# A change to a kernel

A Trainium2 kernel in raw Bass. Each change is traced through the code before it is run; then its result is given, and at the end why.

## The inputs

From the reference program:

~~~python
D_MODEL = 1024
BATCH = 1
SEQ = 512
DEPTH = 1
GRID_W = 64
CTX_LEN = 256
NA_HEADS = 8
NA_HEAD_DIM = 64
NA_WIDTH = NA_HEADS * NA_HEAD_DIM
NA_KH = 8
NA_KW = 16
NA_QB_W = 16
NA_KB_W = NA_QB_W + NA_KW
NA_NCB = GRID_W // NA_QB_W
HG_HEADS = 4
HG_DK = 128
HG_WIDTH = HG_HEADS * HG_DK
HG_CHUNK = 64
MIX_WIDTH = NA_WIDTH + HG_WIDTH
IN_COLS = 3 * NA_WIDTH + 5 * HG_WIDTH
PEER_HEADS = 8
PEER_NKEYS = 128
PEER_EXPERTS = PEER_NKEYS * PEER_NKEYS
PEER_TOPK = 16
PEER_DQ = 256
PEER_BLOCK = 128
N_MOD = 6
EPS = 1e-6
SB_HEADS = 8
SB_HEAD_DIM = 64
SB_WIDTH = SB_HEADS * SB_HEAD_DIM
MLA_HEADS = 8
MLA_NOPE_DIM = 64
MLA_ROPE_DIM = 32
MLA_V_DIM = 64
MLA_Q_RANK = 384
MLA_KV_RANK = 256
MLA_WIDTH = MLA_HEADS * MLA_V_DIM
MLA_QK_DIM = MLA_NOPE_DIM + MLA_ROPE_DIM
Q_BLOCK = 128
ROPE_BASE = 10000.0
SPLITS = (SB_WIDTH, SB_WIDTH, SB_WIDTH, SB_WIDTH,
          MLA_Q_RANK, MLA_KV_RANK, MLA_ROPE_DIM, MLA_WIDTH,
          D_MODEL, D_MODEL)
IN_WIDTH = int(sum(SPLITS))
def setup_inputs(seed=0):
    out = dict(first_inputs(seed))
    for name, value in second_inputs(seed + 1).items():
        if name != "x":
            out[name + "_2"] = value
    return out
def setup_inputs(seed=0):
    import zlib
    import numpy as np
    out = dict(_drawn_inputs(seed))
    spreads = {}
    factors = {'ctx': 2.833,
     'b_mod': 5.407,
     'norm1': 5.118,
     'norm2': 3.796,
     'na_rpb': 8.0,
     'hg_lb': 5.201,
     'hg_norm': 6.613,
     'b_ada_2': 8.0,
     'norm_gain_2': 8.0,
     'q_norm_gain_2': 8.0,
     'w_uq_2': 6.682,
     'kv_norm_gain_2': 8.0,
     'w_ukv_2': 3.224,
     'w_branch_b_2': 3.332,
     'final_norm_gain_2': 2.773}
    for name, (base, spread) in spreads.items():
        noise = np.random.default_rng([zlib.crc32(name.encode()), seed]).standard_normal(out[name].shape)
        drawn = base * np.exp(spread * noise) if base else spread * noise
        out[name] = jnp.asarray(drawn.astype(out[name].dtype))
    for name, factor in factors.items():
        out[name] = (out[name] * factor).astype(out[name].dtype)
    return out
~~~

## The kernel

This version passes the check below. Parts that the changes do not touch are left out, as marked.

~~~python
from contextlib import ExitStack
import numpy as np
import concourse.bass as bass
from concourse import mybir
F32 = mybir.dt.float32
F32R = mybir.dt.float32r
U32 = mybir.dt.uint32
I32 = mybir.dt.int32
ALU = mybir.AluOpType
ACT = mybir.ActivationFunctionType
AX = mybir.AxisListType
P = 128
D = 1024
T = 512
C = 256
KT = D // P
# ... lines 17 to 19 left out
HG = 4
EPS = 1e-6
NEG = -1e30
LOWEST = -3e38
NKEYS, TOPK, PH = 128, 16, 8
CHUNK = 512
SLOTS = 2
# ... lines 27 to 38 left out
def col(k, name, a=0, b=None):
    start, count = COL[name]
    return k.cols[:, start + a:start + (count if b is None else b)]
class Kernel:
    def __init__(self, nc, dram, out):
        self.nc, self.dram, self.out = nc, dram, out
# ... lines 45 to 47 left out
        self.chunk, self.mm, self.kind, self.dest, self.N, self.out = chunk, mm, kind, dest, N, out
        self.act, self.dve, self.after_act, self.after_dve, self.before = act, dve, after_act, after_dve, before
def chain(eng, sem, start=0):
    state = [start]
    def link(ins):
        state[0] += 1
        ins.then_inc(sem, 1)
        eng.wait_ge(sem, state[0])
        return state[0]
    link.state = state
# ... lines 58 to 87 left out
    k.at = {name: i for i, (name, _) in enumerate(s)}
    k.used = {}
    k.issued = 0
def chunk_view(k, name):
    i = k.at[name]
    _, kt, n = k.stream[i][1].shape
    return k.ring[:, i % SLOTS, 0:kt * n].rearrange("p (k n) -> p k n", k=kt)
def chunk_landed(k, eng, name):
    i = k.at[name]
    eng.wait_ge(k.ring_full[i % SLOTS], 16 * (i // SLOTS + 1))
def load_chunks(k, eng, last):
    while k.issued <= min(last, len(k.stream) - 1):
        i = k.issued
        if i >= SLOTS:
            sem, value = k.used[i - SLOTS]
# ... lines 103 to 108 stand in the diff
        def sb(name, shape, dt=F32):
            return ctx.enter_context(nc.sbuf_tensor(name, shape, dt))
        ctxT = sb("ctxT", [P, KT, C])
        hcT = sb("hcT", [P, KT, C])
        vnat = sb("vnat", [P, 4, 512])
# ... lines 114 to 120 stand in the diff
        lbt = sb("lbt", [P, 4, 8])
# ... lines 122 to 124 left out
        squared = k.sem("squared")
# ... lines 126 to 132 stand in the diff
        lbs, lb_exp = k.sem("lb_in"), k.sem("lb_exp")
# ... lines 134 to 136 left out
        def feature_job(chunk, n, tokens, kind, dest):
            w = chunk_view(k, chunk)
            src, N = (hT, T) if tokens == "x" else (hcT, C)
# ... lines 140 to 173 left out
        n_mod = 0
        mods = [f"mod{i}" for i in range(4)] + [f"mod{i}" for i in range(4, 12)] + [f"ada{i}" for i in range(6)]
# ... lines 176 to 178 left out
        block = ctx.enter_context(nc.Block())
        @block.sync
        def _(sp):
            sp.dma_start(k.cols[:], k.dram["cols"]).then_inc(load_cols, 16)
            xv = k.dram["xT"].rearrange("(k p) t -> p k t", p=P)
            for h in range(2):
                sp.dma_start(k.xT[:, 4 * h:4 * h + 4, :], xv[:, 4 * h:4 * h + 4, :]).then_inc(load_x[h], 16)
            sp.dma_start(ctxT[:], k.dram["ctxT"].rearrange("(k p) t -> p k t", p=P)).then_inc(load_c, 16)
            load_chunks(k, sp, k.at["in2"] + 1)
            sp.wait_ge(evac, v_last)
            for c in range(NCB):
                k0 = min(max(QB * c - KB // 4, 0), GW - KB)
# ... lines 191 to 197 stand in the diff
            pool.memset(k.ones[:], 1.0).then_inc(ones_ready, 1)
            pool.memset(k.zeros[:], 0.0).then_inc(consts, 1)
            pool.wait_ge(consts, 1)
            pool.affine_select(out=k.ident[:], in_=k.zeros[:, 0:P], compare_op=ALU.not_equal, fill=1.0, base=0,
                               pattern=[[-1, P]], channel_multiplier=1).then_inc(consts, 1)
        @block.vector
        def _(dve):
# ... lines 205 to 241 left out
            for j, job in enumerate(jobs):
                if job.kind == "silu":
                    n += 1
                    dve.wait_ge(evac, j + 1)
                    dve.tensor_tensor(job.dest, ps[:, j % NB, 0:job.N], sig[:, n % 2, :], ALU.mult).then_inc(gated, 1)
                if j == f_last - 1:
                    dve.wait_ge(evac, f_last)
                    for d in range(2):
                        for h in range(HG):
                            i = 4 * d + h
# ... lines 252 to 261 stand in the diff
            act.activation(sgc[:, 0:16], k.cols[:, 0:16], ACT.Sigmoid).then_inc(sg_c, 1)
            act.wait_ge(lbs, 2)
            act.activation(lbt[:, 0:2, :], lbt[:, 0:2, :], ACT.Exp).then_inc(lb_exp, 1)
# ... lines 265 to 290 left out
        def _(pe):
# ... lines 292 to 298 left out
            for t in range(KT):
# ... lines 300 to 316 stand in the diff
                if job.chunk != now:
                    now = job.chunk
                    chunk_landed(k, pe, now)
                if j >= NB:
                    pe.wait_ge(evac, j - NB + 1)
                    if jobs[j - NB].kind == "silu":
                        pe.wait_ge(gated, silu_before[j - NB])
# ... lines 324 to 331 stand in the diff
    items = [(2 * hp + s, c) for hp in range(4) for c in range(NCB) for s in range(2)]
    N = len(items)
    variant = [0, 1, 1, 2]
    with ExitStack() as ctx:
        def sb(name, shape, dt=F32):
            return ctx.enter_context(nc.sbuf_tensor(name, shape, dt))
# ... lines 338 to 340 left out
        s_sb = sb("s_sb", [P, 3, 512])
# ... lines 342 to 346 left out
        exped, recip, normed = k.sem("na_exp"), k.sem("na_recip"), k.sem("na_normed")
        turned, turned_sb, summed, stored = (k.sem("na_turned"), k.sem("na_turned_sb"), k.sem("na_pv"),
                                             k.sem("na_stored"))
        block = ctx.enter_context(nc.Block())
        @block.sync
        def _(sp):
            for r in range(ROWS):
# ... lines 354 to 359 stand in the diff
            for v, off in enumerate((16, 8, 0)):
                pool.tensor_tensor(bias[:, v].rearrange("p a h m -> p (a h) m"),
                                   toep[:, :, :, off:off + KB].rearrange("p a h m -> p (a h) m"),
                                   mask[:, v, :].unsqueeze(1).to_broadcast([P, ROWS * NH, KB]),
                                   ALU.add).then_inc(table, 1)
        @block.tensor
        def _(pe):
            def scores(i):
# ... lines 368 to 377 left out
            def turn(i):
                pe.wait_ge(normed, i + 1)
                if i >= 2:
                    pe.wait_ge(turned_sb, i - 1)
                for j in range(4):
                    last = pe.transpose(ps[:, 2 + i % 2, j * P:(j + 1) * P], s_sb[:, i % 3, j * P:(j + 1) * P],
                                        k.ident[:])
                last.then_inc(turned, 1)
            def values(i):
# ... lines 387 to 389 left out
                if i % 2 == 0 and pair >= 2:
                    pe.wait_ge(stored, pair - 1)
                a = DH * (h % 2)
                for j in range(4):
                    v = (k.vw[:, 2 * c + j, :] if j < 2 else k.vc[:, j - 2, :])[:, h * DH:(h + 1) * DH]
# ... lines 395 to 400 stand in the diff
                if 0 <= n - 2 < N:
# ... lines 402 to 407 stand in the diff
            for n in range(N + 1):
                if n < N:
                    h, c = items[n]
                    dve.wait_ge(scored, n + 1)
                    if n >= 3:
                        dve.wait_ge(turned, n - 2)
# ... lines 414 to 420 left out
                    dve.tensor_reduce(mx[:, n, 2:3], mx[:, n, 0:2], AX.X, ALU.max, negate=True).then_inc(nmax, 1)
                if n >= 1:
                    i = n - 1
                    dve.wait_ge(exped, i + 1)
                    dve.reciprocal(sums[:, i, 1:2], sums[:, i, 0:1]).then_inc(recip, 1)
# ... lines 426 to 431 stand in the diff
                if n < N:
                    act.wait_ge(nmax, n + 1)
                    act.activation(s_sb[:, n % 3, :], s_sb[:, n % 3, :], ACT.Exp, bias=mx[:, n, 2:3],
                                   accum_out=sums[:, n, 0:1]).then_inc(exped, 1)
                if 0 <= n - 2 < N:
                    i = n - 2
                    act.wait_ge(turned, i + 1)
# ... lines 439 to 448 left out
def phase_hgrn(k):
    nc, ps = k.nc, k.ps
    TILES = T // P
    LEV = 7
    with ExitStack() as ctx:
        def sb(name, shape, dt=F32):
            return ctx.enter_context(nc.sbuf_tensor(name, shape, dt))
        kk = sb("kk", [P, HG, T])
        suf = sb("suf", [P, HG, T])
        qd = sb("qd", [P, 2, HG, T])
        kd = sb("kd", [P, 2, HG, T])
        A = sb("A_diag", [P, HG * TILES, P])
# ... lines 461 to 471 left out
        kk_ready, ready, updated = k.sem("kk_ready"), k.sem("level_ready"), k.sem("level_updated")
# ... lines 473 to 476 left out
        def n_ready(d, s):
            return 19 * d + min(2 * s, 19)
        def n_mm(d, s, half=1):
            return 18 * d + (2 * s + half + 1 if s <= LEV else s + 9)
        def n_upd(d, s):
            return 17 * d + min(2 * s, 17)
        def halves(x, s, d):
            v = x.rearrange("p h t -> p (h t)").rearrange("p (n two m) -> p n two m", two=2, m=1 << (s - 1))
            return v[:, :, d, :], v[:, :, 1 - d, :]
        def totals(pre, s, d):
            m = 1 << (s - 1)
            a, b = halves(pre, s, d)
            at = 0 if d else m - 1
            return [x[:, :, at:at + 1].to_broadcast([P, HG * T // (2 * m), m]) for x in (a, b)]
        block = ctx.enter_context(nc.Block())
        @block.sync
        def _(sp):
            sp.dma_start(pred_f, k.dram["pred"].rearrange("p d s t -> p (d s t)")).then_inc(preds, 16)
        @block.gpsimd
        def _(pool):
            for d in range(2):
# ... lines 498 to 503 left out
                for s in range(1, 11):
# ... lines 505 to 520 left out
                    pre = k.fx[d]
# ... lines 522 to 533 left out
        def _(dve):
# ... lines 535 to 552 left out
            for d in range(2):
                if d:
# ... lines 555 to 560 stand in the diff
                            src = ps[:, 2 * half:2 * half + 2, :].rearrange("p b (i t) -> p (b i) t", t=P)
                            dst = A[:, 8 * half:8 * half + 8, :]
# ... lines 563 to 572 left out
                    else:
# ... lines 574 to 577 left out
# ... lines 578 to 594 stand in the diff
# ... lines 595 to 700 left out
class Norm:
# ... lines 702 to 704 left out
        (self.squared, self.summed, self.mean, self.rooted, self.inverse, self.scaled, self.done) = k.norm_sems
# ... lines 706 to 728 left out
    def act_affine(self, act):
        for t in range(self.tiles):
            act.wait_ge(self.scaled, self.t0 + t + 1)
            extra = {} if self.shift is None else {"bias": self.shift[:, t:t + 1]}
            act.activation(self.dst[:, t, :], self.dst[:, t, :], ACT.Copy if self.shift is None else ACT.Identity,
                           scale=self.gain[:, t:t + 1], **extra).then_inc(self.done, 1)
    def wait(self, eng, tiles=None):
        eng.wait_ge(self.done, self.t0 + (self.tiles if tiles is None else tiles))
def phase_route(k):
# ... lines 738 to 761 stand in the diff
        cdve = k.sem("c_dve_chain")
        out_mm, out_sb, a2_ready = k.sem("out_mm"), k.sem("out_sb"), k.sem("c_gain_ready")
        q_mm, q_sb, keys_in = k.sem("peer_q_mm"), k.sem("peer_q_sb"), k.sem("peer_keys_loaded")
        s_mm, s_ready, s_used = k.sem("peer_s_mm"), k.sem("peer_s_ready"), k.sem("peer_s_used")
# ... lines 766 to 777 stand in the diff
            load_chunks(k, sp, k.at["wq3"])
        @block.gpsimd
        def _(pool):
            pool.iota(io16[:], pattern=[[1, TOPK]], base=0, channel_multiplier=0).then_inc(io_ready, 1)
# ... lines 782 to 795 stand in the diff
            link = chain(dve, cdve)
            dve.scalar_tensor_tensor(a2[:], k.mod[:, 32:40], 1.0, col(k, "norm2"), ALU.add, ALU.mult)\
               .then_inc(a2_ready, 1)
            for n in range(KT):
                dve.wait_ge(out_mm, n + 1)
                dve.scalar_tensor_tensor(k.xT[:, n, :], ps[:, n % 4, :], k.mod[:, 16 + n:17 + n], k.xT[:, n, :],
                                         ALU.mult, ALU.add).then_inc(out_sb, 1)
# ... lines 803 to 868 stand in the diff
            norm.act_square(act)
# ... lines 870 to 890 stand in the diff
                if n % 4 == 0:
                    chunk_landed(k, pe, f"out{n // 4}")
# ... lines 893 to 898 left out
# ... lines 899 to 905 stand in the diff
                    pe.wait_ge(q_sb, n - 3)
                w = chunk_view(k, f"wq{n // 4}")
                for t in range(KT):
# ... lines 909 to 938 stand in the diff
            return ctx.enter_context(nc.sbuf_tensor(name, shape, dt))
# ... lines 940 to 946 stand in the diff
        NI = TB // G
        def turns(eng, body):
            with eng.Fori(0, T // (2 * TB)) as o:
                for half in range(2):
                    with eng.Fori(0, NI) as i:
                        body(o, half, i, o * (2 * NI) + i + half * NI)
# ... lines 953 to 975 stand in the diff
                    if j % 4 == 3:
                        last.then_inc(mixed, 1)
            turns(pe, body)
        @block.scalar
        def _(act):
            def body(o, half, i, n):
                for b in range(4):
                    act.wait_ge(mixed, n * 4 + (b + 5))
                    if b == 0:
                        act.wait_ge(wrote[half], 16 * (o + 1))
                    act.activation(gs[half][:].rearrange("p a t -> p t a")[:, bass.ds(i * G + 4 * b, 4), :],
                                   ps[:, b, :].rearrange("p (t a) -> p t a", a=NKEYS), ACT.Copy).then_inc(evac, 1)
# ... lines 988 to 1009 left out
def phase_experts(k):
    nc, ps = k.nc, k.ps
    GE = EXPERT_TILES
    NG = NKEYS // GE
    with ExitStack() as ctx:
        def sb(name, shape, dt=F32):
            return ctx.enter_context(nc.sbuf_tensor(name, shape, dt))
# ... lines 1017 to 1038 left out
        block = ctx.enter_context(nc.Block())
# ... lines 1040 to 1210 left out
    def add(self, chunk, mm, out, act=None, dve=None, after_act=False, after_dve=0, before=None):
# ... lines 1212 to 1215 left out
        return sum(x.act is not None for x in self.list[:n]), sum(x.dve is not None for x in self.list[:n])
    def run_pe(self, pe, first=0, last=None):
# ... lines 1218 to 1235 left out
    def run_act(self, act, first=0, last=None):
# ... lines 1237 to 1242 left out
    def run_dve(self, dve, first=0, last=None):
# ... lines 1244 to 1255 left out
    nc, ps = k.nc, k.ps
    hT = k.mixT
    with ExitStack() as ctx:
        def sb(name, shape, dt=F32):
            return ctx.enter_context(nc.sbuf_tensor(name, shape, dt))
# ... lines 1261 to 1269 left out
        pos_i, turns = rope_x[:, 0, :].bitcast(I32), rope_s[:, 0, :]
# ... lines 1271 to 1336 left out
        block = ctx.enter_context(nc.Block())
# ... lines 1338 to 1355 left out
        def _(sp):
            R = slice(NOPE, QKD)
            sp.dma_start(pos_i[R], k.dram["positions"].to_broadcast([ROPE, T])).then_inc(rope_in, 16)
            sp.dma_start(k.rope_cols[R], k.dram["rope_cols"]).then_inc(rope_in, 16)
            load_chunks(k, sp, k.at["ukv"] + SLOTS)
        @block.gpsimd
        def _(pool):
            pool.wait_ge(jobs.by_dve, jobs.counts(kpe_job)[1])
            pool.tensor_copy(k.mk[R], k_pe[R].unsqueeze(1).to_broadcast([ROPE, NH, T]))
# ... lines 1365 to 1405 left out
    nc, ps = k.nc, k.ps
    TT = T // P
    items = [(kind, h, i) for kind in ("stick", "soft") for h in range(NH) for i in range(TT)]
    N = len(items)
    NHD = 2 * NH
    with ExitStack() as ctx:
        def sb(name, shape, dt=F32):
            return ctx.enter_context(nc.sbuf_tensor(name, shape, dt))
# ... lines 1414 to 1421 left out
        cdve, ready = k.sem("at_dve_chain"), k.sem("at_ready")
        turned, turned_sb, summed, stored = (k.sem("at_turned"), k.sem("at_turned_sb"), k.sem("at_summed"),
                                             k.sem("at_stored"))
        block = ctx.enter_context(nc.Block())
# ... lines 1426 to 1428 left out
        def _(pool):
            for j, base in enumerate((0, 1)):
                pool.affine_select(out=cmask[:, j, :], in_=k.zeros[:, 0:P], compare_op=ALU.is_gt, fill=NEG,
                                   base=base, pattern=[[-1, P]], channel_multiplier=1).then_inc(made, 1)
# ... lines 1433 to 1535 left out
def phase_merge2(k):
    nc, ps = k.nc, k.ps
    hT = k.mixT
    with ExitStack() as ctx:
        def sb(name, shape, dt=F32):
            return ctx.enter_context(nc.sbuf_tensor(name, shape, dt))
        sg, merged = sb("gates2", [P, KT, T]), sb("merged", [P, KT, T])
        rt = sb("h_root", [P, T])
        weighed, stored = k.sem("b_weighed"), k.sem("out_stored")
# ... lines 1545 to 1577 left out
        block = ctx.enter_context(nc.Block())
        @block.sync
        def _(sp):
            load_chunks(k, sp, k.at["wo1"])
            o = k.out.rearrange("(k p) t -> p k t", p=P)
            for n in range(0, KT, 2):
                norm.wait(sp, n + 2)
                sp.dma_start(o[:, n:n + 2, :], k.mixT[:, n:n + 2, :]).then_inc(stored, 16)
            sp.wait_ge(stored, 16 * (KT // 2))
        @block.vector
        def _(dve):
            jobs.run_dve(dve)
            dve.wait_ge(jobs.by_dve, 3 * KT)
            norm.dve_scale(dve)
        @block.scalar
        def _(act):
            jobs.run_act(act)
            act.wait_ge(jobs.by_dve, 3 * KT)
            norm.act_square(act)
            norm.act_root(act)
            norm.act_affine(act)
        @block.tensor
        def _(pe):
            jobs.run_pe(pe)
            norm.pe_sum(pe)
def second_block(k, sb):
    with ExitStack() as outs:
        k.sz, k.mz = sb("sz", [P, 4, T], where=outs), sb("mz", [P, 4, T], where=outs)
        with ExitStack() as qkv:
            k.sq, k.sk, k.sv = (sb(n, [P, 4, T], where=qkv) for n in ("sq", "sk", "sv"))
            k.mq, k.mk = (sb(n, [P, NH, T], where=qkv) for n in ("mq", "mk"))
            k.mv = sb("mv", [P, 4, T], where=qkv)
            phase_project2(k)
            phase_attend2(k)
        phase_merge2(k)
def build(nc, dram, out):
    with ExitStack() as ctx:
        k = Kernel(nc=nc, dram=dram, out=out)
        def sem(name, n=None):
            if n is None:
                return ctx.enter_context(nc.semaphore(name))
            return [ctx.enter_context(nc.semaphore(f"{name}{i}")) for i in range(n)]
        def sb(name, shape, dt=F32, where=ctx):
            return where.enter_context(nc.sbuf_tensor(name, shape, dt))
        k.sem = sem
        k.norm_sems = [sem(f"norm_{x}") for x in ("squared", "summed", "mean", "rooted", "inverse", "scaled", "done")]
        k.norms, k.norm_tiles = 0, 0
        k.ps = ctx.enter_context(nc.psum_tensor("ps", [P, 8, 512], F32))
# ... lines 1626 to 1630 left out
# ... lines 1631 to 1636 stand in the diff
        with ExitStack() as hg:
# ... lines 1638 to 1643 left out
            with ExitStack() as na:
                k.qT = sb("qT", [P, 4, T], where=na)
                k.kT = sb("kT", [P, 4, T + C], where=na)
                k.vw = sb("vw", [P, 8, 512], where=na)
                k.vc = sb("vc", [P, 2, 512], where=na)
                phase_project(k)
                phase_neighbourhood(k)
            phase_hgrn(k)
        k.gates = nc.dram_tensor("gates", [NKEYS, NKEYS, T], F32, kind="Internal").ap()
        with ExitStack() as peer:
            k.selT = sb("selT", [P, 3, T], where=peer)
            k.io_int = sb("io_int", [P, P], I32, where=peer)
            k.iota = sb("iota", [P, P], where=peer)
            phase_route(k)
            phase_spread(k)
        phase_experts(k)
        second_block(k, sb)
def lay_out(inputs):
    f = {n: np.asarray(a) for n, a in inputs.items()}
    def columns(v):
# ... lines 1664 to 1696 left out
def kernel(**inputs):
# ... lines 1698 to 1701 left out
    dram = {name[3:]: nc.dram_tensor(name, a.shape, mybir.dt.from_np(a.dtype), kind="ExternalInput").ap()
# ... lines 1703 to 1707 left out
~~~

## The check

Each version is built for the chip and then run in the instruction-level simulator with its race detector on. The run must end, and the outputs must be finite and agree with the reference within bounds. A version can fail by a data race, a semaphore race, a deadlock, NaN or inf, wrong values, a read of memory that it has not written, or a refusal by the build. The simulator fills memory that was never written with NaN and refuses most reads of bytes that still belong to an earlier tile. The race detector takes semaphore waits and drains, with what follows from them, as order. Queue order serves between TensorE's matmuls and transposes, except in the row-tile case below; on another engine it does not order a compute instruction's write after an earlier compute instruction's read, whatever the distance. It also counts as data races, when nothing orders them, two engines on one PSUM bank and 32-partition quadrant, reads included; two matmuls from different row tiles of one tiling mode into one bank and quadrant; and two Pool instructions in which different Q7 cores both read or both write the same 16 partitions, the cores being counted from each operand's start partition. A wait on an engine's compute instruction covers its earlier compute instructions. Most reads of SBUF or PSUM bytes last written under another tensor's name are refused, padding included.

## Change 1, to the kernel above

~~~diff
--- before.py
+++ after.py
@@ -103,6 +103,14 @@
             eng.wait_ge(sem, value)
         eng.dma_start(chunk_view(k, k.stream[i][0]), k.stream[i][1]).then_inc(k.ring_full[i % SLOTS], 16)
         k.issued += 1
+def modulation(k, pe, name, rhs, at, width):
+    chunk_landed(k, pe, name)
+    w = chunk_view(k, name)
+    for n in range(4):
+        for t in range(KT):
+            last = pe.matmul(k.ps[:, 7, at + width * n:at + width * (n + 1)], w[:, t, n * P:(n + 1) * P],
+                             rhs[:, t, :], start=t == 0, stop=t == KT - 1)
+    last.then_inc(k.mod_done, 1)
 def phase_project(k):
     nc, ps = k.nc, k.ps
     with ExitStack() as ctx:
@@ -114,7 +122,7 @@
         rx = sb("rx", [P, T])
         rc = sb("rc", [P, C])
         sig = sb("sig", [P, 2, 512])
-        sc = sb("sc", [P, KT, 2])
+        sc = k.sc
         sgc = sb("sgc", [P, 24])
         m1 = sb("m1", [P, 16, 2])
         a1 = sb("a1", [P, 8, 2])
@@ -126,7 +134,7 @@
         summed = k.sem("a_summed")
         silu_c = k.sem("silu_c")
         sg_c = k.sem("sigmoid_c")
-        mod_done = k.sem("mod_done")
+        mod_done = k.mod_done = k.sem("mod_done")
         root_in, root_out = k.sem("a_root_in"), k.sem("a_root_out")
         scaled, modulated, affine = k.sem("h_scaled"), k.sem("h_modulated"), k.sem("mod_affine")
         proj, evac, gated = k.sem("proj_done"), k.sem("proj_evac"), k.sem("proj_gated")
@@ -191,7 +199,7 @@
                 for r in range(ROWS):
                     sp.dma_start(k.vw[KB * (r % 4):KB * (r % 4) + KB, 2 * c + r // 4, :],
                                  vnat[GW * (r % 2) + k0:GW * (r % 2) + k0 + KB, r // 2, :]).then_inc(moved, 16)
-            load_chunks(k, sp, k.at["ada5"] + SLOTS)
+            load_chunks(k, sp, k.at["in7"] + SLOTS)
             sp.wait_ge(moved, 16 * NCB * ROWS)
         @block.gpsimd
         def _(pool):
@@ -252,10 +260,6 @@
                             for f in (k.fx[d], k.fc[d]):
                                 dve.tensor_scalar(f[:, h, :], f[:, h, :], lbt[:, 1, i:i + 1], lbt[:, 0, i:i + 1],
                                                   ALU.mult, ALU.add)
-            dve.wait_ge(mod_done, n_mod)
-            link(dve.tensor_tensor(k.mod[:], ps[:, 7, 0:96].rearrange("p (j s) -> p j s", s=2)[:, :, 0],
-                                   col(k, "b_mod"), ALU.add))
-            link(dve.tensor_tensor(k.ada[:], ps[:, 7, 96:120], col(k, "b_ada_2"), ALU.add))
         @block.scalar
         def _(act):
             act.wait_ge(load_cols, 16)
@@ -300,17 +304,8 @@
                 last = pe.matmul(ps[:, 6, 0:C], k.ones[:], hcT[:, t, :], start=t == 0, stop=t == KT - 1)
             last.then_inc(summed, 1)
             pe.wait_ge(silu_c, 2)
-            def modulation(names, rhs, first, width):
-                for i, name in enumerate(names):
-                    chunk_landed(k, pe, name)
-                    w = chunk_view(k, name)
-                    for n in range(4):
-                        at = first + width * (4 * i + n)
-                        for t in range(KT):
-                            last = pe.matmul(ps[:, 7, at:at + width], w[:, t, n * P:(n + 1) * P], rhs[:, t, :],
-                                             start=t == 0, stop=t == KT - 1)
-                    last.then_inc(mod_done, 1)
-            modulation([f"mod{i}" for i in range(4)], sc, 0, 2)
+            for i in range(4):
+                modulation(k, pe, f"mod{i}", sc, 8 * i, 2)
             pe.wait_ge(modulated, 2 * KT)
             now = None
             for j, job in enumerate(jobs):
@@ -324,8 +319,6 @@
                 for i, (a, b) in enumerate(job.mm):
                     last = pe.matmul(ps[:, j % NB, 0:job.N], a, b, start=i == 0, stop=i == KT - 1)
                 last.then_inc(proj, 1)
-            modulation([f"mod{i}" for i in range(4, 12)], sc, 32, 2)
-            modulation([f"ada{i}" for i in range(6)], col(k, "c_2").unsqueeze(2), 96, 1)
 def phase_neighbourhood(k):
     nc, ps = k.nc, k.ps
     WIN = ROWS * KB
@@ -354,6 +347,7 @@
                 sp.dma_start(toep[QB * r:QB * r + QB], k.dram["rpb_shifted"][:, ROWS - 1 - r:2 * ROWS - 1 - r])\
                   .then_inc(loaded, 16)
             sp.dma_start(mask[:], k.dram["win_mask"]).then_inc(loaded, 16)
+            load_chunks(k, sp, k.at["ada5"] + SLOTS)
         @block.gpsimd
         def _(pool):
             pool.wait_ge(loaded, 16 * (ROWS + 1))
@@ -395,6 +389,9 @@
                     last = pe.matmul(ps[a:a + DH, 4 + pair % 2, 0:P], v, pT[:, i % 2, j * P:(j + 1) * P],
                                      start=j == 0, stop=j == 3)
                 last.then_inc(summed, 1)
+            mods = [(f"mod{i}", k.sc, 8 * i, 2) for i in range(4, 12)] \
+                + [(f"ada{i}", col(k, "c_2").unsqueeze(2), 96 + 4 * i, 1) for i in range(6)]
+            done = 0
             for n in range(N + 3):
                 if n < N:
                     scores(n)
@@ -402,6 +399,9 @@
                     turn(n - 2)
                 if 0 <= n - 3 < N:
                     values(n - 3)
+                while done < n * len(mods) // (N + 2):
+                    modulation(k, pe, *mods[done])
+                    done += 1
         @block.vector
         def _(dve):
             dve.wait_ge(table, 3)
@@ -426,6 +426,10 @@
                     dve.wait_ge(recip, i + 1)
                     dve.tensor_scalar(s_sb[:, i % 3, :], s_sb[:, i % 3, :], sums[:, i, 1:2], None, ALU.mult)\
                        .then_inc(normed, 1)
+            dve.wait_ge(k.mod_done, 4 + 8 + 6)
+            dve.tensor_tensor(k.mod[:], ps[:, 7, 0:96].rearrange("p (j s) -> p j s", s=2)[:, :, 0],
+                              col(k, "b_mod"), ALU.add)
+            dve.tensor_tensor(k.ada[:], ps[:, 7, 96:120], col(k, "b_ada_2"), ALU.add)
         @block.scalar
         def _(act):
             for n in range(N + 4):
@@ -555,6 +559,17 @@
                     dve.wait_ge(ready, n_ready(0, 9))
                 dve.tensor_scalar(kk[:], k.fx[d][:], -1.0, 1.0, ALU.mult, ALU.add).then_inc(kk_ready, 1)
                 for s in range(10):
+                    if s >= 1:
+                        dve.wait_ge(ready, n_ready(d, s))
+                        pre = k.fx[d]
+                        tot_s, tot_q = totals(pre, s, d)
+                        if s < 9:
+                            side = halves(suf, s, d)[0]
+                            dve.tensor_tensor(side, side, tot_q, ALU.mult).then_inc(updated, 1)
+                        dve.wait_ge(updated, n_upd(d, s) - 1)
+                        side = halves(pre, s, d)[1]
+                        dve.tensor_tensor(side, side, tot_s, ALU.mult).then_inc(updated, 1)
+                        dve.wait_ge(updated, n_upd(d, s))
                     if s <= LEV:
                         for half in range(2):
                             dve.wait_ge(level_mm, n_mm(d, s, half))
@@ -578,17 +593,6 @@
                         else:
                             dve.tensor_copy(aoff[:, :, 2:6, :], ps[:, 0:4, :].rearrange("p h (i t) -> p h i t", t=P))\
                                .then_inc(level_cp, 1)
-                    if s >= 1:
-                        dve.wait_ge(ready, n_ready(d, s))
-                        pre = k.fx[d]
-                        tot_s, tot_q = totals(pre, s, d)
-                        if s < 9:
-                            side = halves(suf, s, d)[0]
-                            dve.tensor_tensor(side, side, tot_q, ALU.mult).then_inc(updated, 1)
-                        dve.wait_ge(updated, n_upd(d, s) - 1)
-                        side = halves(pre, s, d)[1]
-                        dve.tensor_tensor(side, side, tot_s, ALU.mult).then_inc(updated, 1)
-                        dve.wait_ge(updated, n_upd(d, s))
             for h in range(HG):
                 dve.wait_ge(norm_mm, h + 1)
                 dve.tensor_scalar(root[:, h, :], ps[:, h, :], 1.0 / P, EPS, ALU.mult, ALU.add).then_inc(rin, 1)
@@ -738,24 +742,27 @@
     nc, ps = k.nc, k.ps
     TT = T // P
     HH = 2 * PH
+    UH = 4
+    UP = UH // 2
+    UNITS = TT * HH // UH
     with ExitStack() as ctx:
         def sb(name, shape, dt=F32):
             return ctx.enter_context(nc.sbuf_tensor(name, shape, dt))
         qp = sb("peer_q", [P, HH, T])
         keys = sb("peer_keysT", [P, HH, NKEYS])
-        s_sb = sb("peer_s", [P, 2, HH, NKEYS])
-        s_cut = sb("peer_s_cut", [P, HH, NKEYS])
-        val = sb("peer_val", [P, HH, TOPK])
-        ind = sb("peer_ind", [P, HH, TOPK], U32)
-        indf = sb("peer_indf", [P, HH, TOPK])
-        cand = sb("peer_cand", [P, PH, TOPK * TOPK])
+        s_sb = sb("peer_s", [P, 4, UH, NKEYS])
+        s_cut = sb("peer_s_cut", [P, UH, NKEYS])
+        val = sb("peer_val", [P, UH, TOPK])
+        ind = sb("peer_ind", [P, 2, UH, TOPK], U32)
+        indf = sb("peer_indf", [P, UH, TOPK])
+        cand = sb("peer_cand", [P, UP, TOPK * TOPK])
         cand_cut = s_cut[:].rearrange("p (h two) n -> p h (two n)", two=2)
-        top = sb("peer_top", [P, PH, TOPK])
-        pos = sb("peer_pos", [P, PH * TOPK], U32)
-        half = sb("peer_half", [P, 2, PH * TOPK], U32)
-        pick = sb("peer_pick", [P, 2, PH * TOPK, TOPK])
-        sel = sb("peer_sel", [P, 3, PH * TOPK])
-        small = sb("peer_small", [P, 2, PH])
+        top = sb("peer_top", [P, TT, PH, TOPK])
+        pos = sb("peer_pos", [P, UP * TOPK], U32)
+        half = sb("peer_half", [P, 2, UP * TOPK], U32)
+        pick = sb("peer_pick", [P, 2, 2, UP * TOPK, TOPK])
+        sel = sb("peer_sel", [P, TT, 3, PH * TOPK])
+        small = sb("peer_small", [P, 2, TT, PH])
         io16 = sb("io16", [P, TOPK], I32)
         rt = sb("c_root", [P, T])
         a2 = sb("c_gain", [P, 8])
@@ -766,12 +773,19 @@
         io_ready, shifted, exped = k.sem("io_ready"), k.sem("top_shifted"), k.sem("top_exp")
         split, picked, selected = k.sem("pos_split"), k.sem("picked"), k.sem("selected")
         eqs, indexed, ind_cast = k.sem("pick_eq"), k.sem("peer_indexed"), k.sem("peer_ind_cast")
-        turned, stored = k.sem("sel_turned"), k.sem("sel_stored")
+        turned = k.sem("sel_turned")
         norm = Norm(k, k.xT, k.mixT, rt[:], 7, KT, a2, k.mod[:, 24:32])
         k.used[k.at["out0"]], k.used[k.at["out1"]] = (out_mm, 4), (out_mm, 8)
         for i in range(4):
             k.used[k.at[f"wq{i}"]] = (q_mm, 4 * i + 4)
         block = ctx.enter_context(nc.Block())
+        def in_order(queries, scores):
+            for n in range(HH + 1):
+                if n < HH:
+                    queries(n)
+                if n and n % UH == 0:
+                    for tt in range(TT):
+                        scores(TT * (n // UH - 1) + tt)
         @block.sync
         def _(sp):
             sp.dma_start(keys[:], k.dram["keysT"]).then_inc(keys_in, 16)
@@ -782,14 +796,16 @@
             pool.iota(k.io_int[:], pattern=[[1, P]], base=0, channel_multiplier=0).then_inc(io_ready, 1)
             pool.wait_ge(io_ready, 2)
             pool.tensor_copy(k.iota[:], k.io_int[:]).then_inc(io_ready, 1)
-            for tt in range(TT):
-                pool.wait_ge(indexed, tt + 1)
-                pool.tensor_copy(indf[:], ind[:]).then_inc(ind_cast, 1)
-                pool.wait_ge(ind_cast, tt + 1)
+            for u in range(UNITS):
+                pool.wait_ge(indexed, u + 1)
+                if u:
+                    pool.wait_ge(picked, 2 * u)
+                pool.tensor_copy(indf[:], ind[:, u % 2]).then_inc(ind_cast, 1)
+                pool.wait_ge(ind_cast, u + 1)
                 for i in range(2):
-                    pool.wait_ge(eqs, 2 * tt + i + 1)
-                    p4 = pick[:, i].rearrange("p (h c) a -> p h c a", h=PH)
-                    pool.tensor_tensor(p4, p4, indf[:, i::2, :].unsqueeze(2).to_broadcast([P, PH, TOPK, TOPK]),
+                    pool.wait_ge(eqs, 2 * u + i + 1)
+                    p4 = pick[:, u % 2, i].rearrange("p (h c) a -> p h c a", h=UP)
+                    pool.tensor_tensor(p4, p4, indf[:, i::2, :].unsqueeze(2).to_broadcast([P, UP, TOPK, TOPK]),
                                        ALU.mult).then_inc(picked, 1)
         @block.vector
         def _(dve):
@@ -803,66 +819,67 @@
             dve.wait_ge(out_sb, KT)
             norm.dve_scale(dve)
             dve.wait_ge(io_ready, 3)
-            for tt in range(TT):
-                s = s_sb[:, tt % 2]
-                dve.wait_ge(s_ready, 4 * tt + 4)
-                if tt:
-                    dve.wait_ge(ind_cast, tt)
-                for h in range(HH):
+            def gather(u):
+                c, tt = divmod(u, TT)
+                dve.wait_ge(picked, 2 * u + 2)
+                for i in range(2):
+                    dve.tensor_reduce(sel[:, tt, i, c * UP * TOPK:(c + 1) * UP * TOPK], pick[:, u % 2, i], AX.X, ALU.add)
+            for u in range(UNITS):
+                c, tt = divmod(u, TT)
+                s = s_sb[:, u % 4]
+                dve.wait_ge(s_ready, u + 1)
+                for h in range(UH):
                     last = dve.max(val[:, h, 0:8], s[:, h, :])
                 link(last)
-                for h in range(HH):
-                    dve.max_index(ind[:, h, 0:8], val[:, h, 0:8], s[:, h, :])
+                if u >= 2:
+                    dve.wait_ge(ind_cast, u - 1)
+                for h in range(UH):
+                    dve.max_index(ind[:, u % 2, h, 0:8], val[:, h, 0:8], s[:, h, :])
                     last = dve.match_replace(s_cut[:, h, :], val[:, h, 0:8], s[:, h, :], LOWEST)
                 last.then_inc(s_used, 1)
-                dve.wait_ge(s_used, tt + 1)
-                for h in range(HH):
+                dve.wait_ge(s_used, u + 1)
+                for h in range(UH):
                     last = dve.max(val[:, h, 8:16], s_cut[:, h, :])
                 link(last)
-                for h in range(HH):
-                    last = dve.max_index(ind[:, h, 8:16], val[:, h, 8:16], s_cut[:, h, :])
+                for h in range(UH):
+                    last = dve.max_index(ind[:, u % 2, h, 8:16], val[:, h, 8:16], s_cut[:, h, :])
                 last.then_inc(indexed, 1)
                 c4 = cand[:].rearrange("p h (a b) -> p h a b", a=TOPK)
-                link(dve.tensor_tensor(c4, val[:, 0::2, :].unsqueeze(3).to_broadcast([P, PH, TOPK, TOPK]),
-                                       val[:, 1::2, :].unsqueeze(2).to_broadcast([P, PH, TOPK, TOPK]), ALU.add))
-                for h in range(PH):
-                    last = dve.max(top[:, h, 0:8], cand[:, h, :])
+                link(dve.tensor_tensor(c4, val[:, 0::2, :].unsqueeze(3).to_broadcast([P, UP, TOPK, TOPK]),
+                                       val[:, 1::2, :].unsqueeze(2).to_broadcast([P, UP, TOPK, TOPK]), ALU.add))
+                best = top[:, tt, c * UP:(c + 1) * UP, :]
+                for h in range(UP):
+                    last = dve.max(best[:, h, 0:8], cand[:, h, :])
                 link(last)
-                p3 = pos[:].rearrange("p (h c) -> p h c", h=PH)
-                for h in range(PH):
-                    dve.max_index(p3[:, h, 0:8], top[:, h, 0:8], cand[:, h, :])
-                    last = dve.match_replace(cand_cut[:, h, :], top[:, h, 0:8], cand[:, h, :], LOWEST)
+                p3 = pos[:].rearrange("p (h c) -> p h c", h=UP)
+                for h in range(UP):
+                    dve.max_index(p3[:, h, 0:8], best[:, h, 0:8], cand[:, h, :])
+                    last = dve.match_replace(cand_cut[:, h, :], best[:, h, 0:8], cand[:, h, :], LOWEST)
                 link(last)
-                for h in range(PH):
-                    last = dve.max(top[:, h, 8:16], cand_cut[:, h, :])
+                for h in range(UP):
+                    last = dve.max(best[:, h, 8:16], cand_cut[:, h, :])
                 link(last)
-                for h in range(PH):
-                    last = dve.max_index(p3[:, h, 8:16], top[:, h, 8:16], cand_cut[:, h, :])
+                for h in range(UP):
+                    last = dve.max_index(p3[:, h, 8:16], best[:, h, 8:16], cand_cut[:, h, :])
                 link(last)
                 dve.tensor_scalar(half[:, 0, :], pos[:], 4, None, ALU.logical_shift_right).then_inc(split, 1)
                 dve.tensor_scalar(half[:, 1, :], pos[:], TOPK - 1, None, ALU.bitwise_and).then_inc(split, 1)
-                dve.wait_ge(split, 2 * tt + 2)
+                dve.wait_ge(split, 2 * u + 2)
                 for i in range(2):
-                    dve.tensor_tensor(pick[:, i], half[:, i, :].unsqueeze(2).to_broadcast([P, PH * TOPK, TOPK]),
-                                      io16[:].unsqueeze(1).to_broadcast([P, PH * TOPK, TOPK]),
+                    dve.tensor_tensor(pick[:, u % 2, i], half[:, i, :].unsqueeze(2).to_broadcast([P, UP * TOPK, TOPK]),
+                                      io16[:].unsqueeze(1).to_broadcast([P, UP * TOPK, TOPK]),
                                       ALU.is_equal).then_inc(eqs, 1)
-                if tt:
-                    dve.wait_ge(turned, tt)
-                g = sel[:, 2, :].rearrange("p (h c) -> p h c", h=PH)
-                dve.tensor_tensor(g, top[:], top[:, :, 0:1].to_broadcast([P, PH, TOPK]), ALU.subtract)\
-                   .then_inc(shifted, 1)
-                dve.wait_ge(exped, tt + 1)
-                link(dve.tensor_reduce(small[:, 0, :], g, AX.X, ALU.add))
-                link(dve.reciprocal(small[:, 1, :], small[:, 0, :]))
-                dve.tensor_tensor(g, g, small[:, 1, :].unsqueeze(2).to_broadcast([P, PH, TOPK]), ALU.mult)\
-                   .then_inc(selected, 1)
-                for i in range(2):
-                    dve.wait_ge(picked, 2 * tt + i + 1)
-                    dve.tensor_reduce(sel[:, i, :], pick[:, i], AX.X, ALU.add).then_inc(selected, 1)
-        def finish(act, tt):
-            act.wait_ge(turned, tt + 1)
-            act.activation(k.selT[:, :, tt * P:(tt + 1) * P], ps[:, 4 + tt % 2, 0:3 * P].rearrange("p (i t) -> p i t", t=P),
-                           ACT.Copy).then_inc(stored, 1)
+                if u:
+                    gather(u - 1)
+            g = sel[:, :, 2, :].rearrange("p t (h c) -> p t h c", h=PH)
+            dve.tensor_tensor(g, top[:], top[:, :, :, 0:1].to_broadcast([P, TT, PH, TOPK]), ALU.subtract)\
+               .then_inc(shifted, 1)
+            gather(UNITS - 1)
+            dve.wait_ge(exped, 1)
+            link(dve.tensor_reduce(small[:, 0], g, AX.X, ALU.add))
+            link(dve.reciprocal(small[:, 1], small[:, 0]))
+            dve.tensor_tensor(g, g, small[:, 1].unsqueeze(3).to_broadcast([P, TT, PH, TOPK]), ALU.mult)\
+               .then_inc(selected, 1)
         @block.scalar
         def _(act):
             act.wait_ge(out_sb, KT)
@@ -870,21 +887,23 @@
             norm.act_root(act)
             act.wait_ge(a2_ready, 1)
             norm.act_affine(act)
-            for n in range(HH):
+            def queries(n):
                 act.wait_ge(q_mm, n + 1)
                 act.activation(qp[:, n, :], ps[:, n % 4, :], ACT.Copy).then_inc(q_sb, 1)
+            def scores(u):
+                act.wait_ge(s_mm, u + 1)
+                if u >= 4:
+                    act.wait_ge(s_used, u - 3)
+                act.activation(s_sb[:, u % 4], ps[:, 4 + u % 3, :].rearrange("p (h n) -> p h n", n=NKEYS),
+                               ACT.Copy).then_inc(s_ready, 1)
+            in_order(queries, scores)
+            act.wait_ge(shifted, 1)
+            g = sel[:, :, 2, :]
+            act.activation(g, g, ACT.Exp).then_inc(exped, 1)
             for tt in range(TT):
-                if tt >= 2:
-                    act.wait_ge(s_used, tt - 1)
-                for b in range(4):
-                    act.wait_ge(s_mm, 4 * tt + b + 1)
-                    act.activation(s_sb[:, tt % 2, 4 * b:4 * b + 4, :], ps[:, b, :].rearrange("p (h n) -> p h n", n=NKEYS),
-                                   ACT.Copy).then_inc(s_ready, 1)
-                if tt:
-                    finish(act, tt - 1)
-                act.wait_ge(shifted, tt + 1)
-                act.activation(sel[:, 2, :], sel[:, 2, :], ACT.Exp).then_inc(exped, 1)
-            finish(act, TT - 1)
+                act.wait_ge(turned, tt + 1)
+                act.activation(k.selT[:, :, tt * P:(tt + 1) * P], ps[:, tt, 0:3 * P].rearrange("p (i t) -> p i t", t=P),
+                               ACT.Copy)
         @block.tensor
         def _(pe):
             for n in range(KT):
@@ -899,7 +918,8 @@
                 last.then_inc(out_mm, 1)
             norm.pe_sum(pe)
             norm.wait(pe)
-            for n in range(HH):
+            pe.wait_ge(keys_in, 16)
+            def queries(n):
                 if n % 4 == 0:
                     chunk_landed(k, pe, f"wq{n // 4}")
                 if n >= 4:
@@ -909,30 +929,26 @@
                     last = pe.matmul(ps[:, n % 4, :], w[:, t, n % 4 * P:(n % 4 + 1) * P], k.mixT[:, t, :],
                                      start=t == 0, stop=t == KT - 1)
                 last.then_inc(q_mm, 1)
-            pe.wait_ge(keys_in, 16)
-            pe.wait_ge(q_sb, HH)
-            def turn(tt):
-                pe.wait_ge(selected, 3 * tt + 3)
-                if tt >= 2:
-                    pe.wait_ge(stored, tt - 1)
+            def scores(u):
+                c, tt = divmod(u, TT)
+                pe.wait_ge(q_sb, UH * c + UH)
+                if u >= 3:
+                    pe.wait_ge(s_ready, u - 2)
+                for i in range(UH):
+                    h = UH * c + i
+                    last = pe.matmul(ps[:, 4 + u % 3, i * P:(i + 1) * P], qp[:, h, tt * P:(tt + 1) * P], keys[:, h, :],
+                                     start=True, stop=True)
+                last.then_inc(s_mm, 1)
+            in_order(queries, scores)
+            pe.wait_ge(selected, 1)
+            for tt in range(TT):
                 for i in range(3):
-                    last = pe.transpose(ps[:, 4 + tt % 2, i * P:(i + 1) * P], sel[:, i, :], k.ident[:])
+                    last = pe.transpose(ps[:, tt, i * P:(i + 1) * P], sel[:, tt, i, :], k.ident[:])
                 last.then_inc(turned, 1)
-            for tt in range(TT):
-                for b in range(4):
-                    if tt:
-                        pe.wait_ge(s_ready, 4 * tt - 3 + b)
-                    for i in range(4):
-                        h = 4 * b + i
-                        last = pe.matmul(ps[:, b, i * P:(i + 1) * P], qp[:, h, tt * P:(tt + 1) * P], keys[:, h, :],
-                                         start=True, stop=True)
-                    last.then_inc(s_mm, 1)
-                if tt:
-                    turn(tt - 1)
-            turn(TT - 1)
 def phase_spread(k):
     nc, ps = k.nc, k.ps
     G = 16
+    B = 8
     TB = 64
     with ExitStack() as ctx:
         def sb(name, shape, dt=F32):
@@ -940,7 +956,7 @@
         one2 = sb("one2", [P, G, P])
         one1 = sb("one1", [P, G, P])
         gs = [sb(f"gates_sb{i}", [P, NKEYS, TB]) for i in range(2)]
-        built, mixed, evac = k.sem("onehots"), k.sem("gates_mm"), k.sem("gates_sb")
+        equal, built, mixed, evac = k.sem("onehot_equal"), k.sem("onehots"), k.sem("gates_mm"), k.sem("gates_sb")
         wrote = [k.sem(f"gates_written{i}") for i in range(2)]
         gates = k.gates.rearrange("a b t -> b a t")
         block = ctx.enter_context(nc.Block())
@@ -953,23 +969,32 @@
         @block.vector
         def _(dve):
             def body(o, half, i, n):
-                for j in range(G):
-                    if j % 4 == 0:
-                        dve.wait_ge(mixed, n * 4 + (j // 4 + 1))
-                    t = n * G + j
-                    dve.tensor_scalar(one2[:, j, :], k.iota[:], k.selT[:, 1, bass.ds(t, 1)], None, ALU.is_equal)
-                    last = dve.tensor_scalar(one1[:, j, :], k.iota[:], k.selT[:, 0, bass.ds(t, 1)],
-                                             k.selT[:, 2, bass.ds(t, 1)], ALU.is_equal, ALU.mult)
-                    if j % 4 == 3:
-                        last.then_inc(built, 1)
-            dve.sem_inc(mixed, 4)
+                for q in range(G // B):
+                    dve.wait_ge(mixed, n * (G // 4) + (q + 1) * (B // 4))
+                    for one, which in ((one2, 1), (one1, 0)):
+                        last = dve.tensor_tensor(one[:, q * B:(q + 1) * B, :],
+                                                 k.iota[:].unsqueeze(1).to_broadcast([P, B, P]),
+                                                 k.selT[:, which, bass.ds(n * G + q * B, B)].unsqueeze(2)
+                                                 .to_broadcast([P, B, P]), ALU.is_equal)
+                    last.then_inc(equal, 1)
+            dve.sem_inc(mixed, G // 4)
             turns(dve, body)
+        @block.gpsimd
+        def _(pool):
+            def body(o, half, i, n):
+                for q in range(G // B):
+                    pool.wait_ge(equal, n * (G // B) + (q + 1))
+                    pool.tensor_tensor(one1[:, q * B:(q + 1) * B, :], one1[:, q * B:(q + 1) * B, :],
+                                       k.selT[:, 2, bass.ds(n * G + q * B, B)].unsqueeze(2)
+                                       .to_broadcast([P, B, P]), ALU.mult).then_inc(built, 1)
+            turns(pool, body)
         @block.tensor
         def _(pe):
             def body(o, half, i, n):
                 for j in range(G):
+                    if j % B == 0:
+                        pe.wait_ge(built, n * (G // B) + (j // B + 1))
                     if j % 4 == 0:
-                        pe.wait_ge(built, n * 4 + (j // 4 + 1))
                         pe.wait_ge(evac, n * 4 + (j // 4 + 1))
                     last = pe.matmul(ps[:, j // 4, (j % 4) * P:(j % 4 + 1) * P], one2[:, j, :], one1[:, j, :],
                                      start=True, stop=True)
@@ -1631,6 +1656,7 @@
         k.zeros = sb("zeros", [P, T])
         k.ident = sb("ident", [P, P])
         k.mod = sb("mod", [P, 48])
+        k.sc = sb("silu_c", [P, KT, 2])
         k.ada = sb("ada", [P, 24])
         k.ring_full = sem("ring_full", SLOTS)
         plan_stream(k)
~~~

### Trace

1. The hunks in order.
- New `modulation` writes bank 7 at `at + width * n` and increments `k.mod_done`.
- `sc` becomes persistent `k.sc`; `mod_done` is kept on `k`.
- Project's loads stop at `in7 + SLOTS`. Its DVE tail and its late modulations go.
- Neighbourhood gains loads to `ada5 + SLOTS`, 14 modulations on PE, and the DVE writes of `k.mod` and `k.ada`.
- HGRN moves the level update ahead of the level copy.
- Route is cut into 16 units of 4 half-heads, with reshaped buffers, the semaphore `stored` dropped, and scores in banks 4 to 6.
- Spread uses groups of 8, DVE comparisons, a Pool multiply and semaphore `equal`.
- Build allocates `silu_c`, [P,8,2].

2. Are all modulation columns written? Project runs i=0..3 at 8i, width 2: columns 0..31. Neighbourhood's mod4 starts at 32 and mod11 ends at 88+8=96. ada0 starts at 96; ada5 starts at 116 and ends at 120. The tail reads 0:96 and 96:120, so the ranges match. Each `start` clears the has_written bits of the bank but not its data (the Trainium skill, PSUM), and each 8-step group ends before the next starts, so finished columns survive.

3. Does neighbourhood run all 14? N=32, so n runs 0..34 with bound 14n//34: n=0 gives 0, n=3 gives 1, n=17 gives 7, n=34 gives 14. `mod_done` reaches 4+14=18, the value in `dve.wait_ge(k.mod_done, 4 + 8 + 6)`. The printed work uses banks 2 and 3 for turns, 4 and 5 for values. The bank of `scores` is left out, so its absence from bank 7 is not shown.

4. Can the ring stall? Project asks for two chunks past `in7`; neighbourhood's SP then continues. Chunk i waits for the use of i-2, so mod6 needs mod4's increment, which PE gives without needing mod6. After ada5 come two more chunks, freed by increments 17 and 18. SP issues these after the table loads, so the bias tables are not held back. The stream order and the `k.used` entries are left out; `in7` being project's last chunk cannot be read here.

5. Who writes the moved operands? `k.sc` is filled by project under the tensor name `silu_c`, and PE waits `silu_c` ≥ 2 before the first read. `k.cols` is also used by route, so it lives on. The last `k.mod` and `k.ada` writes carry no increment; the printed consumer of `k.mod` is route, two blocks later. The `k.mk` copy by Pool in project2 also crosses a block without one. That the block exit orders this is not printed; all such handovers rest on it.

6. HGRN: does the swap make a cycle? Trip s=1 waits `ready` ≥ 2, updates `suf`, waits `updated` ≥ 1, updates `pre`, waits 2, then copies level 1. At s=5 the values are 10, 9, 10. At s=9 they are 18, 16, 17, since `suf` is skipped. For d=1 the bases are 19 and 17. Copy s-1 still precedes update s, so only copy s is later. A cycle needs Pool's level s to wait on copy s. A race needs PE to read `pre` or `suf` itself at level s. Pool's and PE's bodies are left out; the separate `qd` and `kd` operands make both unlikely, not impossible.

7. Route, PE against ACT. Both follow `in_order`: queries 0..4, scores 0..3, on to queries 12..15, scores 8..11, scores 12..15. Scores 0 waits `q_sb` ≥ 4, which ACT supplies before its own scores. Scores 3 reuses bank 4 and waits `s_ready` ≥ 1; scores 15 waits 13, unit 12, the same bank 4. ACT at u=4 waits `s_used` ≥ 1 before slot 0; at u=15 it waits 12, unit 11, slot 3. Queries stay in banks 0..3 and the norm in 7, so no bank is shared unordered.

8. Route, DVE reuse. Is any write only queue-ordered after a read? `val` was last read by the `cand` add, which is linked. `s_cut` doubles as `cand_cut`; its `max_index` read precedes the same linked add, and its later reads are linked before the next unit. `pos` is read before the `split` wait. `half` was read by the comparisons; links of the next unit cover them, since a wait on an engine's compute instruction covers its earlier compute instructions. `ind[:, u % 2]` waits `ind_cast` ≥ u-1: u=2 waits 1 for unit 0, u=15 waits 14 for unit 13.

9. `pick[:, u % 2]`: unit 2 overwrites slot 0 after `gather(0)`, run at the end of unit 1 behind `picked` ≥ 2; unit 2's links cover that reduce. Pool reuses `indf` after `picked` ≥ 2u, and multiplies after `eqs` ≥ 2u+i+1; u=15 needs 31 and 32, both supplied. `gather(15)` waits 32.

10. Indices and shapes. Unit u=6 is c=1, tt=2: half-heads 4..7, peer heads 2 and 3, `top[:, 2, 2:4]`, `sel` columns 32:64. `indf[:, i::2]` is [P,2,16], spread to [P,2,16,16], matching `p4`. `cand_cut` is [P,2,256]. Half 0 is pos>>4 and pairs with `val[:, 0::2]`, so i=0 picks the right list. All 8 heads and 4 tiles are covered. Buffers shrink overall: `s_sb` goes from 16 to 8 KiB, while `sel` grows only from 1.5 to 6.

11. Route's end. `shifted` goes to 1, ACT exponentiates, `exped` to 1; the sum and reciprocal are linked, and the scaling increments `selected`. PE's wait of 1 covers all earlier reduces. Transposes enter banks 0..3, whose query data ACT had read: PE waited `q_sb` ≥ 16 in scores 12. ACT reads bank tt after `turned` ≥ tt+1 while PE moves to another bank. The missing `stored` guards nothing, as each tile has its own bank.

12. Spread. `mixed` is seeded with 4. At n=0 DVE waits 2 and 4; at n=1 it waits 6 and 8, PE having read slots 0..7 and 0..15; at n=31 it waits 126 and 128. `equal` follows the `one1` write, covering `one2`. Pool waits 2n+q+1 and increments `built`; PE waits 2n+1 at j=0 and 2n+2 at j=8, ending at 64. DVE's rewrite of `one1` follows PE, which followed Pool. The product is the old one. Pool's operands are all SBUF, so its lack of PSUM access (the Trainium skill, GPSIMD Engine Reference) is respected, and input and output start on the same partitions, so each core keeps its own 16. Free shapes are [8,128] throughout.

13. Weighing. No fault follows from printed lines. Most exposed is HGRN's early update, ordered by `dve.wait_ge(ready, n_ready(d, s))`, with its Pool and PE partners unprinted. Among printed accesses the riskiest is the alternating `pick`, closed by `dve.wait_ge(picked, 2 * u + 2)` in `gather` and the links after it. Doubt also stays over the unprinted bank of `scores`. The forecast is a pass.

Verdict before the run: it passes the check (chance of passing: 84 in 100).

### Result

The version passed the check.

## Why change 1 passed

A near version failed with a data race:

~~~text
RaceCondition: Single-core race (core 0)
WRITE(peer_indf) without proper synchronization with prior op READ(peer_indf) which is Pool instruction #57, but this WRITE is only synchronized with Pool instructions through #56.
Prior Instruction I-3336 :  PL TensorTensor wait:S[pick_eq]>=1 out=[dt.float32@peer_pick_set:[[2048, 128], [1, 512]]] in=[dt.float32@peer_pick_set:[[2048, 128], [1, 512]], dt.float32@peer_indf_set:[[64, 128], [32, 2], [0, 16], [1, 16]]] op=AluOpType.mult  update:S[picked]++1
Current Instruction I-3340 :  PL TensorCopy wait:S[peer_indexed]>=2 out=[dt.float32@peer_indf_set:[[64, 128], [1, 64]]] in=[dt.uint32@peer_ind_set+64:[[128, 128], [1, 64]]]  update:S[peer_ind_cast]++1
~~~

From that version to this one:

~~~diff
--- before.py
+++ after.py
@@ -799,4 +799,6 @@
             for u in range(UNITS):
                 pool.wait_ge(indexed, u + 1)
+                if u:
+                    pool.wait_ge(picked, 2 * u)
                 pool.tensor_copy(indf[:], ind[:, u % 2]).then_inc(ind_cast, 1)
                 pool.wait_ge(ind_cast, u + 1)
@@ -1624,5 +1626,5 @@
             jobs.run_pe(pe)
             norm.pe_sum(pe)
-def second_block(k, sb, dbg, stop):
+def second_block(k, sb):
     with ExitStack() as outs:
         k.sz, k.mz = sb("sz", [P, 4, T], where=outs), sb("mz", [P, 4, T], where=outs)
@@ -1632,13 +1634,7 @@
             k.mv = sb("mv", [P, 4, T], where=qkv)
             phase_project2(k)
-            if dbg and stop == "F":
-                dbg(k)
-                return
             phase_attend2(k)
-            if dbg and stop == "G":
-                dbg(k)
-                return
         phase_merge2(k)
-def build(nc, dram, out, stop=None, dbg=None):
+def build(nc, dram, out):
     with ExitStack() as ctx:
         k = Kernel(nc=nc, dram=dram, out=out)
@@ -1678,13 +1674,6 @@
                 k.vc = sb("vc", [P, 2, 512], where=na)
                 phase_project(k)
-                if stop != "A":
-                    phase_neighbourhood(k)
-                if dbg and stop in ("A", "B1"):
-                    dbg(k)
-                    return
+                phase_neighbourhood(k)
             phase_hgrn(k)
-            if dbg and stop == "B2":
-                dbg(k)
-                return
         k.gates = nc.dram_tensor("gates", [NKEYS, NKEYS, T], F32, kind="Internal").ap()
         with ExitStack() as peer:
@@ -1693,16 +1682,7 @@
             k.iota = sb("iota", [P, P], where=peer)
             phase_route(k)
-            if dbg and stop == "C":
-                dbg(k)
-                return
             phase_spread(k)
-            if dbg and stop == "D":
-                dbg(k)
-                return
         phase_experts(k)
-        if dbg and stop == "E":
-            dbg(k)
-            return
-        second_block(k, sb, dbg, stop)
+        second_block(k, sb)
 def lay_out(inputs):
     f = {n: np.asarray(a) for n, a in inputs.items()}
~~~

The easiest place to break is Pool's single `indf` buffer. Before the change, DVE waited for both `picked` increments at the end of each tile, so the next `indexed` increment implied that Pool's multiplies were done. Now `gather(u - 1)` comes late in unit u, after `last.then_inc(indexed, 1)`. `indexed` ≥ 2 therefore says nothing about the multiplies of unit 0.

The near version shows this. I-3340, a TensorCopy waiting `peer_indexed` ≥ 2 (u=1), writes `peer_indf`. I-3336, the multiply waiting `pick_eq` ≥ 1 (u=0, i=0), reads it. The write was ordered only through Pool instruction #56, and the read is #57. The added `pool.wait_ge(picked, 2 * u)` waits for 2 at u=1 and 30 at u=15, which covers both multiplies of the preceding unit.

The deciding rule is in the check's text and the message: queue order on Pool does not order a write after an earlier read. The Trainium skill (GPSIMD Engine Reference) says that each Q7 core finishes its share before starting the next instruction, and both operands start at partition 0. Each core thus rewrites only what it has itself read, so chip harm looks unlikely (not run).

`ind` and `pick` alternate by `u % 2`, held by `ind_cast` ≥ u-1 and by the `picked` wait in `gather`.

The trace in hindsight. The forecast was right. Step 9 decided it: "Pool reuses `indf` after `picked` ≥ 2u" is the very line the near version lacks, though step 13 ranked `pick` as riskiest and named `indf` nowhere.

Step 7 is false in "on to queries 12..15, scores 8..11, scores 12..15": `in_order` runs queries 12, scores 8..11, queries 13..15, then scores 12..15. Its waits and banks recount correctly.

Steps 3, 4, 5 and 6 left doubts on unprinted lines: the bank of `scores`, the stream order, the handover between blocks, and HGRN's Pool and PE bodies. The pass settles all four for the simulator only.

To carry over. When software pipelining moves a consumer's wait past the increment that releases another engine's next trip, recheck each single buffer that engine reuses. On Pool, this checker wants a covering wait or an explicit drain between its earlier read and its own rewrite.
